# A change to a kernel

A Trainium2 kernel in raw Bass. Each change is traced through the code before it is run; then its result is given, and at the end why.

## The inputs

From the reference program:

~~~python
D_MODEL = 1024
BATCH = 1
SEQ = 256
DEPTH = 2
BLOCK = 128
EPS = 1e-6
ROPE_BASE = 10000.0
MLA_HEADS = 8
MLA_NOPE = 64
MLA_ROPE = 32
MLA_V = 64
MLA_Q_RANK = 384
MLA_KV_RANK = 256
RET_HEADS = 8
RET_DK = 64
RET_DV = 128
SWA_HEADS = 16
SWA_KV_HEADS = 2
SWA_DIM = 64
WINDOW = 128
SB_HEADS = 8
SB_DIM = 64
D_FF = 3584
N_EXPERTS = 8
TOP_K = 2
MOE_BLOCK = 256
AB_SPLITS = (MLA_Q_RANK, MLA_KV_RANK, MLA_ROPE, RET_HEADS * RET_DK, RET_HEADS * RET_DK, RET_HEADS * RET_DV, RET_HEADS * RET_DV)
AB_IN = sum(AB_SPLITS)
AB_MIX = MLA_HEADS * MLA_V + RET_HEADS * RET_DV
CD_SPLITS = (SWA_HEADS * SWA_DIM, SWA_KV_HEADS * SWA_DIM, SWA_KV_HEADS * SWA_DIM, SB_HEADS * SB_DIM, SB_HEADS * SB_DIM, SB_HEADS * SB_DIM)
CD_IN = sum(CD_SPLITS)
CD_MIX = SWA_HEADS * SWA_DIM + SB_HEADS * SB_DIM
kernel_name = "hybrid_mla_retention_swa_stickbreak_moe"
_drawn_inputs = setup_inputs
def setup_inputs(seed: int = 0) -> dict:
    key = jax.random.key(seed)
    ks = iter(jax.random.split(key, 32))
    NE = (DEPTH + 1) // 2
    NO = DEPTH // 2
    def w(shape, fan_in):
        return jax.random.normal(next(ks), shape, jnp.float32) * (fan_in ** -0.5)
    def gain(shape):
        return 1.0 + 0.02 * jax.random.normal(next(ks), shape, jnp.float32)
    return {
        'x': jax.random.normal(next(ks), (BATCH, SEQ, D_MODEL), jnp.float32),
        'ab_norm': gain((NE, D_MODEL)),
        'ab_w_in': w((NE, D_MODEL, AB_IN), D_MODEL),
        'mla_q_norm': gain((NE, MLA_Q_RANK)),
        'mla_w_uq': w((NE, MLA_Q_RANK, MLA_HEADS * (MLA_NOPE + MLA_ROPE)), MLA_Q_RANK),
        'mla_kv_norm': gain((NE, MLA_KV_RANK)),
        'mla_w_ukv': w((NE, MLA_KV_RANK, MLA_HEADS * (MLA_NOPE + MLA_V)), MLA_KV_RANK),
        'ret_gn': gain((NE, RET_HEADS * RET_DV)),
        'ab_w_out': w((NE, AB_MIX, D_MODEL), AB_MIX),
        'ffn_norm': gain((NE, D_MODEL)),
        'ffn_w_gate': w((NE, D_MODEL, D_FF), D_MODEL),
        'ffn_w_up': w((NE, D_MODEL, D_FF), D_MODEL),
        'ffn_w_down': w((NE, D_FF, D_MODEL), D_FF),
        'cd_norm': gain((NO, D_MODEL)),
        'cd_w_in': w((NO, D_MODEL, CD_IN), D_MODEL),
        'swa_sinks': 0.5 * jax.random.normal(next(ks), (NO, SWA_HEADS), jnp.float32),
        'cd_w_out': w((NO, CD_MIX, D_MODEL), CD_MIX),
        'moe_norm': gain((NO, D_MODEL)),
        'moe_router': w((NO, D_MODEL, N_EXPERTS), D_MODEL),
        'moe_w_gate': w((NO, N_EXPERTS, D_MODEL, D_FF), D_MODEL),
        'moe_w_up': w((NO, N_EXPERTS, D_MODEL, D_FF), D_MODEL),
        'moe_w_down': w((NO, N_EXPERTS, D_FF, D_MODEL), D_FF),
        'final_norm': gain((D_MODEL,)),
    }
def setup_inputs(seed=0):
    import zlib
    import numpy as np
    out = dict(_drawn_inputs(seed))
    spreads = {}
    factors = {'mla_q_norm': 8.0,
     'mla_kv_norm': 3.275,
     'ret_gn': 3.955,
     'cd_norm': 3.147,
     'swa_sinks': 26.665,
     'final_norm': 7.989,
     'ffn_norm': 3.0,
     'moe_norm': 4.513}
    for name, (base, spread) in spreads.items():
        noise = np.random.default_rng([zlib.crc32(name.encode()), seed]).standard_normal(out[name].shape)
        drawn = base * np.exp(spread * noise) if base else spread * noise
        out[name] = __import__('jax').numpy.asarray(drawn.astype(out[name].dtype))
    for name, factor in factors.items():
        out[name] = (out[name] * factor).astype(out[name].dtype)
    return out
~~~

## The kernel

This version passes the check below. Parts that the changes do not touch are left out, as marked.

~~~python
from contextlib import ExitStack
import concourse.bass as bass
from concourse import mybir
# ... lines 4 to 9 stand in the diff
P = 128
TB = 2
D = 1024
KD = D // P
EPS = 1e-6
MASKED = -1e30
Q_RANK, KV_RANK, ROPE = 384, 256, 32
# ... lines 17 to 25 left out
KM = MIX // P
FF = 3584
FC = 512
NFC = FF // FC
NE = 8
CAP = 128
IN_CH = 8
UNIT = 1024
NBUF = 4
SLOT = 2048
SLOT_BYTES = SLOT * 4
# ... lines 37 to 39 left out
U_CD_IN = U_FFN + 12 * NFC
CD_UNITS = 22
U_CD_OUT = U_CD_IN + CD_UNITS
U_MOE = U_CD_OUT + KM
MOE_SLOTS = 14
def moe_items():
    items = [("g", 0), ("u", 0)]
    for c in range(1, NFC):
        items += [("g", c), ("u", c), ("d", c - 1)]
    return items + [("d", NFC - 1)]
# ... lines 50 to 56 stand in the diff
    _at += _w
NCONST = _at
FIRST_CONST = CONST_AT["incl"]
def trunk(nc, x, consts, decay_t, ab_w_in, w_uq, w_ukv, ab_w_out, f_gate, f_up, f_down,
          cd_w_in, cd_w_out, router, m_gate, m_up, m_down, moe_gain, final_gain, out):
    with ExitStack() as ctx:
        base = 16640
        def place(name, shape, dt=F32, at=None):
            return nc.alloc_sbuf_tensor_at(name, shape, dt, offset=base + at)[tuple(slice(None) for _ in shape)]
        H_AT, XN_AT, XT_AT, SPLIT_AT = 0, 8192, 16384, 32768
        RING_AT = SPLIT_AT + 32768
        CONST_BYTES = 4 * NCONST
        CONST_OFF = RING_AT + 7 * SLOT_BYTES
        ARENA = CONST_OFF + (CONST_BYTES + 63) // 64 * 64 + 1024
# ... lines 71 to 74 left out
        xn = place("xn", [P, TB, D], at=XN_AT)
# ... lines 76 to 78 left out
        w_hi = place("w_hi", [P, NBUF, UNIT], F32R, at=SPLIT_AT)
# ... lines 80 to 84 left out
        def const(name, a=0, b=None):
            o = CONST_AT[name]
            return cst[:, o + a:o + (CONST_WIDTHS[name] if b is None else b)]
# ... lines 88 to 120 left out
        bv1 = place("bv1", [P, TB, 512], at=L1_AT + 27648)
        sb_sp = [place(f"sb_sp{i}", [P, 384], at=L1_AT + 32768 + 1536 * i) for i in range(3)]
        sb_a = [place(f"sb_a{i}", [P, 384], at=L1_AT + 40960 + 1536 * i) for i in range(3)]
        mixT1_hi = place("mixT1_hi", [P, KM, 256], F32R, at=ARENA)
        mixT1_lo_swa = place("mixT1_lo_swa", [P, 8, 256], F32R, at=XN_AT)
        mixT1_lo_sb = place("mixT1_lo_sb", [P, 4, 256], F32R, at=XT_AT)
# ... lines 127 to 140 stand in the diff
        fgain = place("fgain", [P, D], at=CONST_OFF + 4 * CONST_AT["causal"])
        router_sb = place("router_sb", [P, KD, NE], at=SMALL + 768)
        ss, rms, rstd = small[:, 0:2], small[:, 2:4], small[:, 4:6]
        ss4, rs4, ri4 = small[:, 8:12], small[:, 12:16], small[:, 16:20]
        mx, nm, sm = small[:, 20:52], small[:, 52:84], small[:, 84:116]
        snk, rsm = small[:, 116:148], small[:, 148:180]
        pb = [ctx.enter_context(nc.psum_tensor(f"bank{i}", [P, 512], F32))[:, :] for i in range(8)]
        def sem(name):
            return ctx.enter_context(nc.semaphore(name))
        slot_full = [sem(f"slot_full{s}") for s in range(MOE_SLOTS)]
        hi_ready, split_ready, unit_used = (sem(n) for n in ("hi_ready", "split_ready", "unit_used"))
        dve_step, act_step = sem("dve_step"), sem("act_step")
        tables_in = sem("tables_in")
        consts_in, x_in, decay_in, router_in, gain_in, g_moe_in, rows_scaled, out_done = (
            sem(n) for n in ("consts_in", "x_in", "decay_in", "router_in", "gain_in", "g_moe_in", "rows_scaled",
                             "out_done"))
        sq_done, rms_done, rstd_done, xn_done, xT_banked, xT_hi_done, xT_done, h_done = (
            sem(n) for n in ("sq_done", "rms_done", "rstd_done", "xn_done", "xT_banked", "xT_hi_done",
                             "xT_done", "h_done"))
        proj_done = sem("proj_done")
        mix_done, mixT_banked, mixT_hi_done, mixT_done, outp_banked = (
            sem(n) for n in ("mix_done", "mixT_banked", "mixT_hi_done", "mixT_done", "outp_banked"))
        lat_rms, lat_inverse, lat_banked, latT_done, qkv_banked, qh_done, kvh_done, nope_done, qrope_done, \
            kcat_done, rqk_done, q_banked, k_banked, r_banked, qT_done, kT_done, rT_done, silu_rg = (
                sem(n) for n in ("lat_rms", "lat_inverse", "lat_banked", "latT_done", "qkv_banked", "qh_done",
                                 "kvh_done", "nope_done", "qrope_done", "kcat_done", "rqk_done", "q_banked",
                                 "k_banked", "r_banked", "qT_done", "kT_done", "rT_done", "silu_rg"))
        s_banked, nm_done, exp_done, pT_banked, pT_done, pv_done = (
            sem(n) for n in ("s_banked", "nm_done", "exp_done", "pT_banked", "pT_done", "pv_done"))
        mla_out = sem("mla_out")
        ret_banked, ret_decayed, ret_out, gn_var, gn_sd, gn_out = (
            sem(n) for n in ("ret_banked", "ret_decayed", "ret_out", "gn_var", "gn_sd", "gn_out"))
        f_silu, f_prod, f_hi_done, f_lo_done = (
            sem(n) for n in ("f_silu", "f_prod", "f_hi_done", "f_lo_done"))
        cd_evac, cT_banked, cT_act, cT_dve, p_done = (
            sem(n) for n in ("cd_evac", "cT_banked", "cT_act", "cT_dve", "p_done"))
        z_banked, ln_done, sp_done, acc_banked, t_done, a_done, sb_pv = (
            sem(n) for n in ("z_banked", "ln_done", "sp_done", "acc_banked", "t_done", "a_done",
                             "sb_pv"))
# ... lines 180 to 194 stand in the diff
            def __call__(self, ins):
                self.n += 1
                ins.then_inc(self.sem, 1)
            def settle(self):
                self.eng.wait_ge(self.sem, self.n)
        vs, as_ = Steps(dve_step), Steps(act_step)
        def f32(ap):
            return ap.bitcast(F32)
        def bc(ap, n, at=1):
# ... lines 204 to 206 left out
        def mm3(out_, a_hi, a_lo, b_hi, b_lo, first, last, **kw):
            nc.tensor.matmul(out_, a_hi, b_hi, start=first, stop=False, **kw)
            nc.tensor.matmul(out_, a_hi, b_lo, start=False, stop=False, **kw)
            return nc.tensor.matmul(out_, a_lo, b_hi, start=False, stop=last, **kw)
        def hi_unit(act, src, buf, width, full, unit):
            act.wait_ge(*full)
            act.wait_ge(unit_used, unit + 1)
            nc.scalar.activation(w_hi[:, buf, 0:width], src, ACT.Copy).then_inc(hi_ready, 1)
# ... lines 215 to 218 left out
        class InProj:
# ... lines 220 to 232 left out
            def evac(self, act, i, jj):
                act.wait_ge(unit_used, self.unit0 + 8 * i + 4 * jj + 4 + NBUF)
# ... lines 235 to 264 left out
            def pe(self, pe):
                w = self.width
                with pe.Fori(0, IN_CH // 2) as i:
                    for jj in range(2):
                        pe.wait_ge(proj_done, IN_CH * self.layer + 2 * i + jj + 1)
                        for u in range(4):
# ... lines 271 to 280 left out
                            ins.then_inc(unit_used, 1)
            def load(self, sp, i, jj, half):
                dst = ring[2 * jj + half][:, 0:4 * self.width].rearrange("p (k n) -> p k n", k=4)
                src = self.w[:, half, :, bass.ds(i, 1), jj * self.width:(jj + 1) * self.width].rearrange(
                    "p k a n -> p (k a) n")
                sp.dma_start(dst, src).then_inc(slot_full[2 * jj + half], 16)
# ... lines 287 to 293 left out
        def sums_of_squares(act, use, by_block):
            for tb in range(TB):
                if use:
                    act.wait_ge(h_done, 4 * use - (2 * (1 - tb) if by_block else 0))
                nc.scalar.activation(xn[:, tb, :], h[:, tb, :], ACT.Square,
                                     accum_out=ss[:, tb:tb + 1]).then_inc(sq_done, 1)
            act.wait_ge(sq_done, 2 * use + 2)
            nc.scalar.activation(rms, ss, ACT.Sqrt, bias=const("eps", 0, 1), scale=1.0 / D).then_inc(rms_done, 1)
# ... lines 302 to 304 left out
        def turned_act(act, use, gain, dst):
            for k in range(KD):
                act.wait_ge(xT_banked, 4 * use + k // 2 + 1)
                nc.scalar.activation(dst[:, k, :], norm_bank(use, k), ACT.Copy,
                                     scale=const(gain, k, k + 1)).then_inc(xT_hi_done, 1)
# ... lines 310 to 398 left out
        class Softmax:
# ... lines 400 to 458 left out
            def act_step(self, act, i):
                if i < self.heads:
# ... lines 461 to 464 left out
                    for t, (a, b) in enumerate(((0, P), (P, 384))):
                        nc.scalar.activation(p_sb[i % 2][:, a:b], s_sb[i % 2][:, a:b], ACT.Exp,
                                             bias=nm[:, 2 * i + t:2 * i + t + 1],
                                             accum_out=sm[:, 2 * i + t:2 * i + t + 1]).then_inc(exp_done, 1)
# ... lines 469 to 489 left out
        def l0_act(act):
            act.wait_ge(proj_done, IN_CH + 2)
            for tb in range(TB):
                as_(nc.scalar.activation(mix[:, tb, 0:Q_RANK], proj[:, tb, 0:Q_RANK], ACT.Square,
                                         accum_out=ss4[:, tb:tb + 1]))
                as_(nc.scalar.activation(mix[:, tb, Q_RANK:A_KR], proj[:, tb, A_KV:A_KR], ACT.Square,
                                         accum_out=ss4[:, 2 + tb:3 + tb]))
            as_.settle()
            nc.scalar.activation(rs4[:, 0:2], ss4[:, 0:2], ACT.Sqrt, bias=const("eps", 0, 1),
                                 scale=1.0 / Q_RANK).then_inc(lat_rms, 1)
            nc.scalar.activation(rs4[:, 2:4], ss4[:, 2:4], ACT.Sqrt, bias=const("eps", 0, 1),
                                 scale=1.0 / KV_RANK).then_inc(lat_rms, 1)
# ... lines 502 to 506 left out
            for nh in range(2):
                for tb in range(TB):
                    ins = nc.scalar.activation(qh[:, tb, nh * 384:nh * 384 + 384],
                                               pb[3 + 2 * nh + tb][:, 0:384], ACT.Copy,
                                               scale=ri4[:, tb:tb + 1])
            ins.then_inc(qh_done, 1)
            act.wait_ge(qkv_banked, 2)
            for nh in range(2):
                for tb in range(TB):
                    ins = nc.scalar.activation(kvh[:, tb, nh * 512:nh * 512 + 512],
                                               pb[(7, 0, 1, 2)[2 * nh + tb]], ACT.Copy,
                                               scale=ri4[:, 2 + tb:3 + tb])
# ... lines 519 to 784 left out
        def l1_act(act):
            def evac(c):
                act.wait_ge(unit_used, U_CD_IN + CHUNK_END[c] + NBUF)
                for tb in range(TB):
                    bank, scale = pb[2 * (c % 2) + tb], rstd[:, tb:tb + 1]
# ... lines 790 to 794 left out
                    else:
                        dst = (None, sq1[:, tb, 0:512], sq1[:, tb, 512:1024], bqk1[:, tb, 0:512],
# ... lines 797 to 799 left out
            def cT_out(r, scale):
                act.wait_ge(cT_banked, r + 1)
                b = T_BLOCKS[r]
                nc.scalar.activation(cT[:, b:b + 2, :].rearrange("p b t -> p (b t)"), pb[T_BANKS[r]], ACT.Copy,
                                     scale=scale).then_inc(cT_act, 1)
            def exponentials(i):
# ... lines 806 to 808 left out
                for t, (a, b) in enumerate(((0, 129), (129, 386))):
                    nc.scalar.activation(p_sb1[i % 2][:, a:b], s_sb1[i % 2][:, a:b], ACT.Exp, scale=-1.0,
                                         bias=nm[:, 2 * i + t:2 * i + t + 1],
                                         accum_out=sm[:, 2 * i + t:2 * i + t + 1]).then_inc(exp_done, 1)
# ... lines 813 to 881 left out
                vs(nc.vector.tensor_scalar(s[:, 0:386:385], const("sinks", i, i + 1).to_broadcast([P, 2]), -1.0, None,
                                           ALU.mult))
# ... lines 884 to 907 left out
                nc.vector.tensor_tensor(v, v, bc(const("before"), 2), ALU.mult).then_inc(sp_done, 1)
# ... lines 909 to 946 left out
        def l1_pe(pe):
            def project(d):
# ... lines 949 to 952 left out
                buf = (U_CD_IN + d) % NBUF
# ... lines 954 to 969 left out
            def output(d):
                n, kp = OUT1_ORDER[d - CD_UNITS]
                buf = (U_CD_IN + d) % NBUF
# ... lines 973 to 1106 left out
        def f_load(sp, kind, c, half):
            s = F_SLOT[kind] + half
            if kind == "d":
                dst = ring[s].rearrange("p (k n) -> p k n", k=2)
                src = f_down[0, bass.ds(c * FC + half * 256, 256), :].rearrange("(k p) n -> p k n", p=P)
            else:
                dst = ring[s].rearrange("p (k n) -> p k n", k=4)
# ... lines 1114 to 1116 left out
        def f_hi(act, kind, c, first, units=range(4)):
# ... lines 1118 to 1121 left out
        def f_lo(dve, kind, first, units=range(4)):
# ... lines 1123 to 1154 left out
        def f_round(act, c):
            act.wait_ge(f_prod, 2 * c + 2)
            nc.scalar.activation(fT_last_hi if isinstance(c, int) and c == NFC - 1 else fT_hi, fg, ACT.Copy).then_inc(f_hi_done, 1)
        def f_prod_dve(dve, c, u_end):
            dve.wait_ge(unit_used, u_end + NBUF)
            for b in range(2):
                dve.wait_ge(f_silu, 2 * c + b + 1)
                v = fg[:, 2 * b:2 * b + 2, :].rearrange("p j t -> p (j t)")
                nc.vector.tensor_tensor(v, v, pb[2 + b], ALU.mult).then_inc(f_prod, 1)
# ... lines 1164 to 1184 left out
        def ffn_dve(dve):
# ... lines 1186 to 1204 left out
            dve.wait_ge(unit_used, U_CD_IN + NBUF)
            add_to_h([4, 5, 6, 7], False)
        def ffn_pe(pe):
# ... lines 1208 to 1218 left out
            pe.wait_ge(f_silu, 2 * (NFC - 1))
            f_gate_up(pe, "g", NFC - 1, G_LAST)
            pe.wait_ge(f_lo_done, 2 * NFC)
            f_gate_up(pe, "u", NFC - 1, G_LAST + 4)
            f_down_pe(pe, G_LAST + 8, False, False)
            pe.wait_ge(f_lo_done, 2 * NFC + 2)
# ... lines 1225 to 1227 left out
        UPE = 2 * len(plan)
# ... lines 1229 to 1236 left out
        def m_used(kind, c, q):
            return unit_used, UPE * q + (U_MOE + 4 * items.index((kind, c)) + 4 + NBUF)
        def m_load(sp, m, e):
            kind, c, half = plan[m]
            s = m_slot[m]
            if kind == "d":
                dst = ring[s].rearrange("p (k n) -> p k n", k=2)
                src = m_down[0, bass.ds(e, 1), c * FC + half * 256:c * FC + half * 256 + 256, :].rearrange(
                    "e (k p) n -> p (e k) n", p=P)
            else:
                dst = ring[s].rearrange("p (k n) -> p k n", k=4)
# ... lines 1248 to 1250 left out
            sp.dma_start(dst, src).then_inc(slot_full[s], 16)
# ... lines 1252 to 1258 left out
        def moe_sp(sp, part):
            n, q0 = len(plan), NE * part
# ... lines 1261 to 1268 left out
        def m_units(item):
            n0 = 4 * items.index(item)
            return [(n // 2, n % 2, n, (U_MOE + n) % NBUF) for n in range(n0, n0 + 4)]
        def m_hi(act, item, q, units=slice(0, 4)):
            for m, u, n, buf in m_units(item)[units]:
                hi_unit(act, m_src(m, u), buf, UNIT, m_loaded(m, q), UPE * q + (U_MOE + n))
# ... lines 1275 to 1280 stand in the diff
                                 ACT.Copy).then_inc(gather_hi, 1)
        def gather_dve(dve, r, q):
            dve.wait_ge(gather_hi, 2 * q + (r + 1))
            nc.vector.tensor_tensor(xe_lo[:, 4 * r:4 * r + 4, :].rearrange("p k t -> p (k t)"), pb[2 + r],
                                    f32(xe_hi[:, 4 * r:4 * r + 4, :].rearrange("p k t -> p (k t)")),
                                    ALU.subtract).then_inc(gathered, 1)
        def gather_pe(pe, r):
            for kk in range(4):
                k = 4 * r + kk
                for tb in range(TB):
# ... lines 1291 to 1308 stand in the diff
                act.wait_ge(h_banked, 7 * q + max(c, 1))
# ... lines 1310 to 1344 stand in the diff
            q0 = NE * part
            if part:
                m_hi(act, ("g", 0), q0)
            for r in range(2):
                gather_act(act, r, q0)
            m_hi(act, ("u", 0), q0)
            silu_(0, q0)
            with act.Fori(0, NE - 1) as e:
                expert(e, e + q0, False)
            expert(NE - 1, q0 + NE - 1, True)
        def moe_dve(dve, part):
            def product(c, q):
                dve.wait_ge(*m_used("u", c, q))
                dve.wait_ge(e_silu, 7 * q + (c + 1))
# ... lines 1359 to 1378 stand in the diff
                    m_lo(dve, ("g", c), q)
                    if c == 1:
                        product(0, q)
                    m_lo(dve, ("u", c), q)
                    rest(c - 1, q)
                    if c < LAST:
# ... lines 1385 to 1411 stand in the diff
                m_lo(dve, ("g", 0), q0)
            for r in range(2):
# ... lines 1414 to 1425 stand in the diff
                for m, u, n, buf in m_units((kind, c)):
                    pe.wait_ge(split_ready, UPE * q + (U_MOE + n + 1))
                    for kk in range(2):
                        k = 4 * plan[m][2] + 2 * u + kk
                        w = slice(kk * 512, kk * 512 + 512)
                        ins = mm3(bank, xe_hi[:, k, :], xe_lo[:, k, :], w_hi[:, buf, w], w_lo[:, buf, w],
                                  k == 0, k == KD - 1)
                    ins.then_inc(unit_used, 1)
            def turn(c, q):
                pe.wait_ge(e_prod, 7 * q + (c + 2))
                if c:
                    pe.wait_ge(hT_lo_done, 7 * q + c)
                for j in range(4):
# ... lines 1439 to 1459 stand in the diff
                    nc.tensor.matmul(pb[SC_BANKS[s]], pickT[:, s // 2, :], y_lo[:, w], start=False,
# ... lines 1461 to 1490 stand in the diff
                pe.wait_ge(e_prod, 7 * q + 1)
                gate_up("g", 0, q)
# ... lines 1493 to 1503 stand in the diff
        lg, gt, eq, rank, sel = (rt[:, a:b] for a, b in ((36, 52), (64, 192), (192, 320), (320, 336), (336, 352)))
        lmax, shf, ex, num, den, rden, cmax, pos1 = (
            rt[:, a:b] for a, b in ((352, 354), (356, 372), (372, 388), (388, 404), (404, 406), (406, 408),
                                    (408, 409), (412, 428)))
        def route_pe(pe):
# ... lines 1509 to 1527 left out
        def route_dve(dve):
            for k in range(KD):
                dve.wait_ge(xT_banked, 12 + k // 2 + 1)
                nc.vector.tensor_scalar(xT32[:, k, :], norm_bank(3, k), const("g_moe", k, k + 1), None,
                                        ALU.mult).then_inc(xT_hi_done, 1)
# ... lines 1533 to 1559 left out
            for tb in range(TB):
                nc.vector.scalar_tensor_tensor(out=xn[:, tb, :], in0=h[:, tb, :], scalar=rstd[:, tb:tb + 1],
                                               in1=g_moe_row, op0=ALU.mult, op1=ALU.mult).then_inc(rows_scaled, 1)
# ... lines 1563 to 1573 left out
            m_lo(dve, ("g", 0), 0)
        def gates(dve):
            dve.wait_ge(exp_logits, 1)
            vs(nc.vector.tensor_tensor(num, ex, sel, ALU.mult))
            vs.settle()
            vs(nc.vector.tensor_reduce(den, num.rearrange("p (t e) -> p t e", e=NE), AX, ALU.add))
            vs.settle()
# ... lines 1581 to 1588 stand in the diff
            most = eng.value_load(cnt_i[0:1, 0:1], min_val=0, max_val=256)
            with eng.If(most > CAP):
                body(eng, 1)
        block = ctx.enter_context(nc.Block())
        @block.sync
        def _(sp):
# ... lines 1595 to 1616 left out
            sp.wait_ge(unit_used, U_AB_OUT + NBUF)
# ... lines 1618 to 1660 left out
            sp.wait_ge(unit_used, U_CD_OUT + NBUF)
# ... lines 1662 to 1666 left out
            for s, last in ((4, 5), (5, 6), (6, 8)):
                sp.wait_ge(split_ready, U_CD_OUT + last)
# ... lines 1669 to 1672 left out
            for s, last in ((0, 11), (1, 12)):
                sp.wait_ge(split_ready, U_CD_OUT + last)
# ... lines 1675 to 1679 left out
            sp.dma_start(out[0].rearrange("(b p) d -> p b d", p=P), xn).then_inc(out_done, 16)
            sp.wait_ge(out_done, 16)
        @block.scalar
        def _(act):
            as_.eng = act
            act.wait_ge(x_in, 16)
            act.wait_ge(consts_in, 16)
            turned_act(act, 0, "g_ab", xT_hi)
            ab.hi(act, 0, 0, range(3))
            ab.act(act)
            act.wait_ge(tables_in, 16)
            l0_act(act)
            mix_act(act)
            f_hi(act, "g", 0, U_FFN, range(3))
            sums_of_squares(act, 1, True)
            turned_act(act, 1, "g_ffn", xT_hi)
            ffn_act(act)
            for d in range(3):
                d_hi(act, d)
            turned_act(act, 2, "g_cd", xT_hi)
            l1_act(act)
            route_act(act)
            moe_act(act, 0)
            overflow(act, moe_act)
            act.wait_ge(moe_done, 1)
            for tb in range(TB):
                nc.scalar.activation(xn[:, tb, :], h[:, tb, :], ACT.Square,
# ... lines 1707 to 1712 stand in the diff
            pe.sem_inc(h_banked, 1)
            norm_pe(pe, 0)
            ab.pe(pe)
            pe.wait_ge(tables_in, 16)
            l0_pe(pe)
            mix_pe(pe)
            norm_pe(pe, 1)
            ffn_pe(pe)
            norm_pe(pe, 2)
            l1_pe(pe)
            norm_pe(pe, 3)
            route_pe(pe)
            moe_pe(pe, 0)
            overflow(pe, moe_pe)
        @block.vector
        def _(dve):
            vs.eng = dve
# ... lines 1730 to 1736 stand in the diff
            turned_dve(dve, 0, "g_ab")
            ab.lo(dve, 0, 0, range(3))
            ab.dve(dve)
            dve.wait_ge(tables_in, 16)
            l0_dve(dve)
            mix_dve(dve)
            inverse_rms(dve, 1)
            dve.wait_ge(rstd_done, 2)
            for tb in range(TB):
                nc.vector.tensor_scalar(xn[:, tb, :], h[:, tb, :], rstd[:, tb:tb + 1], None,
                                        ALU.mult).then_inc(xn_done, 1)
            turned_dve(dve, 1, "g_ffn")
            ffn_dve(dve)
            turned_dve(dve, 2, "g_cd")
            l1_dve(dve)
            route_dve(dve)
            moe_dve(dve, 0)
            overflow(dve, moe_dve)
            dve.wait_ge(gain_in, 16)
            dve.sem_inc(moe_done, 1)
            dve.wait_ge(rms_done, 5)
            nc.vector.reciprocal(rstd, rms).then_inc(rstd_done, 1)
            dve.wait_ge(rstd_done, 5)
            for tb in range(TB):
                nc.vector.scalar_tensor_tensor(out=xn[:, tb, :], in0=h[:, tb, :], scalar=rstd[:, tb:tb + 1],
                                               in1=fgain, op0=ALU.mult, op1=ALU.mult).then_inc(xn_done, 1)
def shape_tables(np):
# ... lines 1764 to 1780 left out
    t["cos_m"], t["sin_m"] = rotary(16)
    t["cos_r"], t["sin_r"] = rotary(32)
    diag = np.where(col > row, f(MASKED), f(0))
    zero = np.zeros((P, P), f)
    t["causal"] = np.concatenate([diag, zero, diag], 1)
    d0 = np.where(col > row, f(-MASKED), (row - col).astype(f))
    d1 = np.where(col > row, (row + P - col).astype(f), f(-MASKED))
# ... lines 1788 to 1793 stand in the diff
    t["eps"] = np.full((P, 8), EPS, f)
    lg = np.log1p(-(2.0 ** (-5.0 - np.arange(RET_H))))
    rel = np.arange(256)[None, None, :] - i[:, None, None]
    decay = np.where(rel >= 0, np.exp(lg[None, :, None] * np.maximum(rel, 0)), 0.0) * RET_DK ** -0.5
    return t, decay.astype(f)
def kernel(**inputs):
    import numpy as np
# ... lines 1801 to 1828 left out
~~~

## The check

Each version is built for the chip and then run in the instruction-level simulator with its race detector on. The run must end, and the outputs must be finite and agree with the reference within bounds. A version can fail by a data race, a semaphore race, a deadlock, NaN or inf, wrong values, a read of memory that it has not written, or a refusal by the build. The simulator fills memory that was never written with NaN and refuses most reads of bytes that still belong to an earlier tile. The race detector takes semaphore waits and drains, with what follows from them, as order. Queue order serves between TensorE's matmuls and transposes, except in the row-tile case below; on another engine it does not order a compute instruction's write after an earlier compute instruction's read, whatever the distance. It also counts as data races, when nothing orders them, two engines on one PSUM bank and 32-partition quadrant, reads included; two matmuls from different row tiles of one tiling mode into one bank and quadrant; and two Pool instructions in which different Q7 cores both read or both write the same 16 partitions, the cores being counted from each operand's start partition. A wait on an engine's compute instruction covers its earlier compute instructions. Most reads of SBUF or PSUM bytes last written under another tensor's name are refused, padding included.

## Change 1, to the kernel above

~~~diff
--- before.py
+++ after.py
@@ -4,6 +4,7 @@
 F32 = mybir.dt.float32
 F32R = mybir.dt.float32r
 I32 = mybir.dt.int32
+U32 = mybir.dt.uint32
 ALU = mybir.AluOpType
 ACT = mybir.ActivationFunctionType
 AX = mybir.AxisListType.X
@@ -50,7 +51,7 @@
 CONST_WIDTHS = dict(
     ident=128, g_ab=8, eps=8, incl=128, negones=128, ones=128, before=128, strict=128, iota=256, cos_m=64, sin_m=64,
     cos_r=128, sin_r=128, causal=384, dist=384, sb_neg=384, lower8=64, g_lat=5, g_mix=12,
-    g_ffn=8, g_cd=8, g_one=12, g_moe=8, sinks=16)
+    g_ffn=8, g_cd=8, g_one=12, g_moe=8, sinks=16, tok=2, spare=1)
 CONST_AT, _at = {}, 0
 for _name, _w in CONST_WIDTHS.items():
     CONST_AT[_name] = _at
@@ -127,14 +128,23 @@
         xe_hi = place("xe_hi", [P, KD, CAP], F32R, at=XT_AT)
         xe_lo = place("xe_lo", [P, KD, CAP], F32R, at=XT_AT + 8192)
         eh = [place(f"eh{i}", [P, FC], at=ARENA + 2048 * i) for i in range(2)]
-        hT_hi = place("hT_hi", [P, 4, CAP], F32R, at=ARENA + 4096)
-        hT_lo = place("hT_lo", [P, 4, CAP], F32R, at=ARENA + 6144)
+        hT_hi = [place(f"hT_hi{i}", [P, 4, CAP], F32R, at=(ARENA + 4096, XT_AT + 4096)[i]) for i in range(2)]
+        hT_lo = [place(f"hT_lo{i}", [P, 4, CAP], F32R, at=(ARENA + 6144, XT_AT + 6144)[i]) for i in range(2)]
         g_moe_row = place("g_moe_row", [P, D], at=XT_AT + 12288)
         y_hi = place("y_hi", [P, D], F32R, at=ARENA + 8192)
-        y_lo = place("y_lo", [P, D], F32R, at=XT_AT + 4096)
-        gate_sums = place("gate_sums", [P, 256], at=CONST_OFF + 4 * CONST_AT["cos_m"] // 32 * 32 + 32)
+        y_rows = place("y_rows", [P, D], at=ARENA + 8192)
+        xe_rows = place("xe_rows", [P, D], at=XT_AT + 12288)
+        y_lo = place("y_lo", [P, D], F32R, at=XT_AT + 12288)
         pick = place("pick", [P, TB, CAP], at=ARENA + 12288)
-        pick_g = place("pick_g", [P, TB, CAP], at=ARENA + 13312)
+        tok_gate = place("tok_gate", [P, TB, NE + 1], at=ARENA + 13312)
+        row_from = place("row_from", [P, 1], U32, at=ARENA + 13440)
+        row_next = place("row_next", [P, 1], U32, at=ARENA + 13472)
+        row_to = place("row_to", [P, 1], U32, at=ARENA + 13504)
+        gate_next = place("gate_next", [P, 1], at=ARENA + 13536)
+        place_gate = place("place_gate", [P, 1], at=ARENA + 13568)
+        spare_row = place("spare_row", [P, 1], at=ARENA + 13600)
+        h_rows = nc.dram_tensor("h_rows", (256 + CAP, D), F32).ap()
+        xn_rows = nc.dram_tensor("xn_rows", (256, D), F32).ap()
         pickT = place("pickT", [P, TB, P], F32R, at=ARENA + 14336)
         rt = place("rt", [P, 1024], at=ARENA + 15360)
         cnt_i = place("cnt_i", [P, 2], I32, at=ARENA + 19456)
@@ -180,15 +190,16 @@
         logits_banked, shifted, exp_logits, sel_done, pos_banked, count_done, moe_done = (
             sem(n) for n in ("logits_banked", "shifted", "exp_logits", "sel_done", "pos_banked", "count_done",
                              "moe_done"))
-        pick_done, y_hi_done, pickT_done = (sem(n) for n in ("pick_done", "y_hi_done", "pickT_done"))
-        prep_done, gather_banked, gather_hi, gathered, pgt_banked, pgt_done, e_silu, e_prod, h_banked, \
-            hT_done, hT_lo_done, y_done, sc_banked, sc_done = (
-                sem("e_" + n) for n in ("prep", "gather_banked", "gather_hi", "gathered", "pgt_banked",
-                                        "pgt_done", "silu", "prod", "h_banked", "hT", "hT_lo", "y",
-                                        "sc_banked", "sc_done"))
+        pick_done, y_scaled, pickT_done = (sem(n) for n in ("pick_done", "y_scaled", "pickT_done"))
+        rows_banked, spare_done, rows_done, row_ready, gates_done = (
+            sem(n) for n in ("rows_banked", "spare_done", "rows_done", "row_ready", "gates_done"))
+        h_out, xn_out, rows_in, added, row_free, h_back = (
+            sem(n) for n in ("h_out", "xn_out", "rows_in", "added", "row_free", "h_back"))
+        gather_banked, gather_hi, gathered, pgt_banked, e_silu, e_prod, h_banked, hT_done, hT_lo_done, y_done, \
+            sc_banked, sc_done = (
+                sem("e_" + n) for n in ("gather_banked", "gather_hi", "gathered", "pgt_banked", "silu", "prod",
+                                        "h_banked", "hT", "hT_lo", "y", "sc_banked", "sc_done"))
         posm = rt[:, 0:16].rearrange("p (e t) -> p e t", t=TB)
-        gate = rt[:, 16:32].rearrange("p (e t) -> p e t", t=TB)
-        place_gate = rt[:, 440:441]
         class Steps:
             def __init__(self, sem, eng=None):
                 self.sem, self.n, self.eng = sem, 0, eng
@@ -1275,6 +1286,7 @@
         def m_lo(dve, item, q, units=slice(0, 4)):
             for m, u, n, buf in m_units(item)[units]:
                 lo_unit(dve, m_src(m, u), buf, UNIT, UPE * q + (U_MOE + n))
+        LAST = NFC - 1
         def gather_act(act, r, q):
             act.wait_ge(gather_banked, 2 * q + (r + 1))
             nc.scalar.activation(xe_hi[:, 4 * r:4 * r + 4, :].rearrange("p k t -> p (k t)"), pb[2 + r],
@@ -1291,18 +1303,58 @@
                     ins = nc.tensor.matmul(pb[2 + r][:, kk * P:kk * P + P], xn[:, tb, k * P:k * P + P],
                                            pick[:, tb, :], start=tb == 0, stop=tb == 1)
             ins.then_inc(gather_banked, 1)
+        def turn_rows(pe, r):
+            for kk in range(4):
+                k = 4 * r + kk
+                ins = nc.tensor.transpose(pb[2 + r][:, kk * P:kk * P + P], xe_rows[:, k * P:k * P + P],
+                                          const("ident"))
+            ins.then_inc(gather_banked, 1)
         def one(e):
             return slice(e, e + 1) if isinstance(e, int) else bass.ds(e, 1)
         def prepare_pick(dve, e, part):
             for tb in range(TB):
                 nc.vector.tensor_scalar(pick[:, tb, :], const("iota", CAP * part, CAP * part + CAP),
                                         posm[:, one(e), tb], None, ALU.is_equal).then_inc(pick_done, 1)
-        def prepare_gates(dve, e, part):
+        def rows_pe(pe, q):
+            pe.wait_ge(pick_done, 2 * q + 2)
             for tb in range(TB):
-                nc.vector.tensor_scalar(pick_g[:, tb, :], const("iota", CAP * part, CAP * part + CAP),
-                                        posm[:, one(e), tb], gate[:, one(e), tb], ALU.is_equal,
-                                        ALU.mult).then_inc(prep_done, 1)
-        LAST = NFC - 1
+                ins = nc.tensor.matmul(pb[7][:, 0:NE + 1], pick[:, tb, :], tok_gate[:, tb, :], start=tb == 0,
+                                       stop=tb == 1)
+            ins.then_inc(rows_banked, 1)
+        def rows_dve(dve, e, q, part):
+            dve.wait_ge(rows_banked, q + 1)
+            found = pb[7][:, 0:1]
+            nc.vector.tensor_scalar(spare_row, found, 0.0, const("spare"), ALU.is_equal, ALU.mult).then_inc(spare_done, 1)
+            nc.vector.tensor_scalar(row_from, found, -1.0, 0.0, ALU.add, ALU.max)
+            nc.vector.tensor_copy(gate_next, pb[7][:, one(e + 1)])
+            dve.wait_ge(spare_done, q + 1)
+            nc.vector.scalar_tensor_tensor(out=row_next, in0=found, scalar=-1.0, in1=spare_row, op0=ALU.add,
+                                           op1=ALU.add).then_inc(rows_done, 1)
+        def moe_gp(gp, part):
+            q0 = NE * part
+            if part:
+                gp.wait_ge(sc_done, 4 * part + 4)
+            else:
+                gp.wait_ge(h_done, 4 * 3)
+            gp.dma_start(h_rows[0:256, :].rearrange("(b p) d -> p b d", p=P), h).then_inc(h_out, 16)
+            if not part:
+                gp.wait_ge(rows_scaled, TB)
+                gp.dma_start(xn_rows.rearrange("(b p) d -> p b d", p=P), xn).then_inc(xn_out, 16)
+            for q in range(q0, q0 + NE - 1):
+                gp.wait_ge(rows_done, q + 2)
+                gp.wait_ge(gather_banked, 2 * q + 2)
+                gp.wait_ge(xn_out, 16)
+                gp.indirect_dma_start(out=xe_rows, out_offset=None, in_=xn_rows,
+                                      in_offset=bass.IndirectOffsetOnAxis(ap=row_from, axis=0)).then_inc(rows_in, 16)
+                gp.wait_ge(row_ready, q + 1)
+                gp.wait_ge(y_scaled, 2 * q + 4)
+                gp.wait_ge(h_out, 16 * (part + 1))
+                gp.indirect_dma_start(out=h_rows, out_offset=bass.IndirectOffsetOnAxis(ap=row_to, axis=0),
+                                      in_=y_rows, in_offset=None, compute_op=ALU.add).then_inc(added, 16)
+                gp.wait_ge(added, 16 * (q - part + 1))
+                gp.sem_inc(row_free, 1)
+            gp.dma_start(h, h_rows[0:256, :].rearrange("(b p) d -> p b d", p=P)).then_inc(h_back, 16)
+            gp.wait_ge(h_back, 16 * (part + 1))
         def moe_act(act, part):
             def silu_(c, q):
                 act.wait_ge(*m_used("g", c, q))
@@ -1310,35 +1362,35 @@
                 nc.scalar.activation(eh[c % 2], pb[2 * (c % 2)], ACT.Silu).then_inc(e_silu, 1)
             def turned(c, q):
                 act.wait_ge(h_banked, 7 * q + (c + 2))
-                nc.scalar.activation(hT_hi.rearrange("p j t -> p (j t)"), pb[6], ACT.Copy).then_inc(hT_done, 1)
-            def outputs(q):
+                if c >= 2:
+                    act.wait_ge(*m_used("d", c - 2, q))
+                else:
+                    act.wait_ge(unit_used, UPE * q + (U_MOE + NBUF))
+                nc.scalar.activation(hT_hi[c % 2].rearrange("p j t -> p (j t)"), pb[6], ACT.Copy).then_inc(hT_done, 1)
+            def outputs(q, last):
                 act.wait_ge(*m_used("d", LAST, q))
-                act.wait_ge(sc_done, 4 * q + 4)
-                act.wait_ge(pgt_done, q + 1)
+                act.wait_ge(row_ready, q + 1)
                 for n in range(2):
-                    nc.scalar.activation(y_hi[:, n * 512:n * 512 + 512], pb[4 + n], ACT.Copy,
-                                         scale=place_gate).then_inc(y_hi_done, 1)
+                    dst = y_hi if last else y_rows
+                    nc.scalar.activation(dst[:, n * 512:n * 512 + 512], pb[4 + n], ACT.Copy,
+                                         scale=place_gate).then_inc(y_scaled, 1)
             def expert(e, q, last):
                 for c in range(1, NFC):
                     m_hi(act, ("g", c), q)
                     m_hi(act, ("u", c), q)
                     turned(c - 1, q)
-                    if c == 1:
-                        act.wait_ge(pgt_banked, q + 1)
-                        nc.scalar.activation(gate_sums, pb[7][:, 0:256], ACT.Copy,
-                                             accum_out=place_gate).then_inc(pgt_done, 1)
                     silu_(c, q)
                     m_hi(act, ("d", c - 1), q)
-                m_hi(act, ("d", LAST), q, slice(0, 3))
+                m_hi(act, ("d", LAST), q, slice(0, 2))
                 turned(LAST, q)
-                m_hi(act, ("d", LAST), q, slice(3, 4))
+                m_hi(act, ("d", LAST), q, slice(2, 4))
                 if last:
-                    outputs(q)
+                    outputs(q, True)
                     return
                 for r in range(2):
                     gather_act(act, r, q + 1)
                 m_hi(act, ("g", 0), q + 1, slice(0, 3))
-                outputs(q)
+                outputs(q, False)
                 m_hi(act, ("g", 0), q + 1, slice(3, 4))
                 m_hi(act, ("u", 0), q + 1)
                 silu_(0, q + 1)
@@ -1359,20 +1411,21 @@
                 nc.vector.tensor_tensor(eh[c % 2], eh[c % 2], pb[2 * (c % 2) + 1], ALU.mult).then_inc(e_prod, 1)
             def rest(c, q):
                 dve.wait_ge(hT_done, 7 * q + (c + 1))
-                nc.vector.tensor_tensor(hT_lo.rearrange("p j t -> p (j t)"), pb[6],
-                                        f32(hT_hi.rearrange("p j t -> p (j t)")),
+                nc.vector.tensor_tensor(hT_lo[c % 2].rearrange("p j t -> p (j t)"), pb[6],
+                                        f32(hT_hi[c % 2].rearrange("p j t -> p (j t)")),
                                         ALU.subtract).then_inc(hT_lo_done, 1)
             def outputs_rest(q):
                 for n in range(2):
                     w = slice(n * 512, n * 512 + 512)
-                    dve.wait_ge(y_hi_done, 2 * q + (n + 1))
+                    dve.wait_ge(y_scaled, 2 * q + (n + 3))
                     ins = nc.vector.scalar_tensor_tensor(out=y_lo[:, w], in0=pb[4 + n], scalar=place_gate,
                                                          in1=f32(y_hi[:, w]), op0=ALU.mult, op1=ALU.subtract)
                 ins.then_inc(y_done, 1)
-            def add(q):
+            def add():
+                dve.wait_ge(h_back, 16 * (part + 1))
                 for s in range(4):
                     tb, w = s // 2, slice((s % 2) * 512, (s % 2) * 512 + 512)
-                    dve.wait_ge(sc_banked, 4 * q + (s + 1))
+                    dve.wait_ge(sc_banked, 4 * part + (s + 1))
                     nc.vector.tensor_tensor(h[:, tb, w], h[:, tb, w], pb[SC_BANKS[s]], ALU.add).then_inc(sc_done, 1)
             def expert(e, q, last):
                 for c in range(1, NFC):
@@ -1385,27 +1438,33 @@
                         m_lo(dve, ("d", c - 1), q)
                         product(c, q)
                     if c == 1:
-                        dve.wait_ge(pgt_done, q + 1)
-                        nc.vector.tensor_scalar(pickT.rearrange("p b t -> p (b t)"), pb[7][:, 0:256], 0.0, None,
-                                                ALU.is_gt).then_inc(pickT_done, 1)
-                    if c == 1 and not last:
-                        prepare_pick(dve, e + 1, part)
-                        prepare_gates(dve, e + 1, part)
+                        if last:
+                            dve.wait_ge(pgt_banked, part + 1)
+                            nc.vector.tensor_scalar(pickT.rearrange("p b t -> p (b t)"), pb[7][:, 0:256], 0.0, None,
+                                                    ALU.is_gt).then_inc(pickT_done, 1)
+                        else:
+                            prepare_pick(dve, e + 1, part)
+                    if c == 2:
+                        dve.wait_ge(row_free, q + (1 - part))
+                        nc.vector.tensor_copy(place_gate, gate_next)
+                        nc.vector.tensor_copy(row_to, row_next).then_inc(row_ready, 1)
+                    if c == 3 and not last:
+                        dve.wait_ge(row_ready, q + 1)
+                        rows_dve(dve, e + 1, q + 1, part)
                 m_lo(dve, ("d", LAST - 1), q, slice(0, 3))
                 product(LAST, q)
                 m_lo(dve, ("d", LAST - 1), q, slice(3, 4))
-                m_lo(dve, ("d", LAST), q, slice(0, 3))
+                m_lo(dve, ("d", LAST), q, slice(0, 2))
                 rest(LAST, q)
-                m_lo(dve, ("d", LAST), q, slice(3, 4))
-                if not last:
-                    for r in range(2):
-                        gather_dve(dve, r, q + 1)
-                    m_lo(dve, ("g", 0), q + 1, slice(0, 3))
-                outputs_rest(q)
-                if not last:
-                    m_lo(dve, ("g", 0), q + 1, slice(3, 4))
-                    m_lo(dve, ("u", 0), q + 1)
-                add(q)
+                m_lo(dve, ("d", LAST), q, slice(2, 4))
+                if last:
+                    outputs_rest(q)
+                    add()
+                    return
+                for r in range(2):
+                    gather_dve(dve, r, q + 1)
+                m_lo(dve, ("g", 0), q + 1)
+                m_lo(dve, ("u", 0), q + 1)
             q0 = NE * part
             if part:
                 prepare_pick(dve, 0, part)
@@ -1414,12 +1473,12 @@
                 gather_dve(dve, r, q0)
             if not part:
                 gates(dve)
-            prepare_gates(dve, 0, part)
             m_lo(dve, ("u", 0), q0)
+            rows_dve(dve, 0, q0, part)
             with dve.Fori(0, NE - 1) as e:
                 expert(e, e + q0, False)
             expert(NE - 1, q0 + NE - 1, True)
-            dve.wait_ge(sc_done, 4 * (q0 + NE) + 4)
+            dve.wait_ge(sc_done, 4 * part + 8)
         def moe_pe(pe, part):
             def gate_up(kind, c, q):
                 bank = pb[2 * (c % 2) + (kind == "u")]
@@ -1439,21 +1498,21 @@
                     ins = nc.tensor.transpose(pb[6][:, j * P:j * P + P], eh[c % 2][:, j * P:j * P + P],
                                               const("ident"))
                 ins.then_inc(h_banked, 1)
-            def down(c, q):
+            def down(c, q, units=slice(0, 4)):
                 pe.wait_ge(hT_lo_done, 7 * q + (c + 1))
                 if c == 0:
-                    pe.wait_ge(y_done, q + 1)
-                for m, u, n, buf in m_units(("d", c)):
+                    pe.wait_ge(y_scaled, 2 * q + 2)
+                for m, u, n, buf in m_units(("d", c))[units]:
                     t = 2 * plan[m][2] + u
                     pe.wait_ge(split_ready, UPE * q + (U_MOE + n + 1))
                     for nn in range(2):
                         w = slice(nn * 512, nn * 512 + 512)
-                        ins = mm3(pb[4 + nn], hT_hi[:, t, :], hT_lo[:, t, :], w_hi[:, buf, w],
+                        ins = mm3(pb[4 + nn], hT_hi[c % 2][:, t, :], hT_lo[c % 2][:, t, :], w_hi[:, buf, w],
                                   w_lo[:, buf, w], c == 0 and t == 0, c == LAST and t == 3)
                     ins.then_inc(unit_used, 1)
-            def scatter(q):
-                pe.wait_ge(y_done, q + 2)
-                pe.wait_ge(pickT_done, q + 1)
+            def scatter():
+                pe.wait_ge(y_done, part + 1)
+                pe.wait_ge(pickT_done, part + 1)
                 for s in range(4):
                     w = slice((s % 2) * 512, (s % 2) * 512 + 512)
                     nc.tensor.matmul(pb[SC_BANKS[s]], pickT[:, s // 2, :], y_hi[:, w], start=True, stop=False)
@@ -1461,30 +1520,33 @@
                                      stop=True).then_inc(sc_banked, 1)
             def expert(q, last):
                 for c in range(1, NFC):
-                    if c == 1:
-                        pe.wait_ge(sc_done, 4 * q + 4)
                     pe.wait_ge(e_prod, 7 * q + c)
                     gate_up("g", c, q)
                     turn(c - 1, q)
-                    if c == 1:
-                        pe.wait_ge(prep_done, 2 * q + 2)
+                    if c == 1 and last:
+                        pe.wait_ge(rows_done, q + 1)
+                        pe.wait_ge(pick_done, 2 * q + 2)
                         for tb in range(TB):
-                            ins = nc.tensor.transpose(pb[7][:, tb * P:tb * P + P], pick_g[:, tb, :],
-                                                      const("ident"))
+                            ins = nc.tensor.transpose(pb[7][:, tb * P:tb * P + P], pick[:, tb, :], const("ident"))
                         ins.then_inc(pgt_banked, 1)
+                    if c == 2 and not last:
+                        pe.wait_ge(rows_done, q + 1)
+                        rows_pe(pe, q + 1)
                     gate_up("u", c, q)
-                    down(c - 1, q)
+                    if c < LAST:
+                        down(c - 1, q)
+                down(LAST - 1, q, slice(0, 2))
                 turn(LAST, q)
+                down(LAST - 1, q, slice(2, 4))
                 if last:
                     down(LAST, q)
-                    scatter(q)
+                    scatter()
                     return
-                pe.wait_ge(pick_done, 2 * q + 4)
+                pe.wait_ge(rows_in, 16 * (q + (1 - part)))
                 for r in range(2):
-                    gather_pe(pe, r)
+                    turn_rows(pe, r)
                 down(LAST, q)
                 first(q + 1)
-                scatter(q)
                 gate_up("u", 0, q + 1)
             def first(q):
                 pe.wait_ge(gathered, 2 * q + 2)
@@ -1493,11 +1555,15 @@
             q0 = NE * part
             pe.wait_ge(rows_scaled, TB)
             pe.wait_ge(pick_done, 2 * q0 + 2)
-            pe.wait_ge(sc_done, 4 * q0 + 4)
+            pe.wait_ge(sc_done, 4 * part + 4)
+            if part:
+                pe.wait_ge(y_done, part)
             for r in range(2):
                 gather_pe(pe, r)
             first(q0)
             gate_up("u", 0, q0)
+            pe.wait_ge(gates_done, 1)
+            rows_pe(pe, q0)
             with pe.Fori(0, NE - 1) as e:
                 expert(e + q0, False)
             expert(q0 + NE - 1, True)
@@ -1581,8 +1647,9 @@
             vs(nc.vector.reciprocal(rden, den))
             vs.settle()
             for tb in range(TB):
-                vs(nc.vector.tensor_scalar(gate[:, 0:NE, tb], num[:, tb * NE:tb * NE + NE], rden[:, tb:tb + 1],
-                                           None, ALU.mult))
+                vs(nc.vector.tensor_scalar(tok_gate[:, tb, 1:NE + 1], num[:, tb * NE:tb * NE + NE],
+                                           rden[:, tb:tb + 1], None, ALU.mult))
+            nc.vector.tensor_copy(tok_gate[:, :, 0], const("tok")).then_inc(gates_done, 1)
             vs.settle()
         def overflow(eng, body):
             eng.wait_ge(count_done, 1)
@@ -1707,6 +1774,10 @@
                                      accum_out=ss[:, tb:tb + 1]).then_inc(sq_done, 1)
             act.wait_ge(sq_done, 10)
             nc.scalar.activation(rms, ss, ACT.Sqrt, bias=const("eps", 0, 1), scale=1.0 / D).then_inc(rms_done, 1)
+        @block.gpsimd
+        def _(gp):
+            moe_gp(gp, 0)
+            overflow(gp, moe_gp)
         @block.tensor
         def _(pe):
             pe.sem_inc(unit_used, NBUF)
@@ -1730,7 +1801,8 @@
             dve.sem_inc(f_lo_done, 2)
             dve.sem_inc(e_prod, 1)
             dve.sem_inc(sc_done, 4)
-            dve.sem_inc(y_done, 1)
+            dve.sem_inc(y_scaled, 2)
+            dve.sem_inc(row_free, 1)
             dve.sem_inc(proj_done, 2)
             dve.wait_ge(x_in, 16)
             dve.wait_ge(consts_in, 16)
@@ -1788,6 +1860,8 @@
     t["dist"] = np.concatenate([d0, d1, d0], 1)
     neg = np.where(row >= col, f(MASKED), f(0))
     t["sb_neg"] = np.concatenate([neg, zero, neg], 1)
+    t["tok"] = np.stack([i + 1, i + P + 1], 1).astype(f)
+    t["spare"] = (i + 257).astype(f)[:, None]
     e = np.arange(8)
     t["lower8"] = np.broadcast_to((e[None, :] < e[:, None]).astype(f).reshape(1, 64), (P, 64))
     t["g_one"] = np.ones((P, KM), f)
~~~

### Trace

1. The diff, in order.
 - `U32` is added. Constants `tok=2` and `spare=1` go at the end of the table.
 - `hT_hi` and `hT_lo` become pairs, with index 1 at XT_AT+4096 and XT_AT+6144.
 - `xe_rows` and `y_lo` sit at XT_AT+12288. `y_rows` aliases `y_hi`.
 - New small tiles lie at ARENA+13312 to 13604. Two DRAM tensors are new: `h_rows` (384 rows) and `xn_rows` (256 rows).
 - Semaphores are exchanged. `rows_pe` uses bank 7, and `rows_dve` makes the indices and the gate.
 - `moe_gp` gathers and scatter-adds by indirect DMA.
 - ACT, DVE and PE expert loops are reordered. The matrix scatter remains for the last expert only.
 - `gates` writes `tok_gate`. Initial increments become `y_scaled` 2 and `row_free` 1.

2. Space and table. The widths sum to 2709 before and 2712 after. That is 10836 and 10848 bytes, and both round up to 10880, so ARENA does not move. `tok_gate` takes 72 bytes from 13312; the later tiles end at 13604, below `pickT` at 14336. In XT: `xe_hi` 0..4096, `hT_hi[1]` ..6144, `hT_lo[1]` ..8192, `xe_lo` ..12288, `xe_rows` ..16384. None of these live together on the same bytes.

3. Is `tok_gate` written before `rows_pe(0)`? `gates` fills columns 1..8 and then column 0 with `.then_inc(gates_done, 1)`, and PE has `pe.wait_ge(gates_done, 1)`. DVE issues `gates`, then the u0 rounding, then `rows_dve`, while PE does u0 and then the wait, so neither blocks the other. The row matmul gives `found` = token+1, or 0 for an empty place.

4. `rows_dve` operands: each instruction has one PSUM input, SBUF outputs of 4 bytes, and legal scalars. `spare_row` is read after `dve.wait_ge(spare_done, q + 1)`, with one increment per call (q=8 meets 9 after eight in part 0). Could the next call overwrite `spare_row` under its reader? It first waits `rows_banked`, which PE posts only after `pe.wait_ge(rows_done, q + 1)`. That closes both the spare tile and bank 7.

5. Are `gate_next` and `row_next` read at c==2 after completion? No direct wait stands there. `product(2,q)` comes just before and waits for the u2 units. PE issues those after its `rows_done, q+1` wait at c==2. For the last expert that wait is at c==1. The read is ordered. The overwrite at c==3 follows `dve.wait_ge(row_ready, q + 1)`.

6. `row_free` by hand: starts at 1. q=0 waits 1; q=1 waits 2, posted after the add of q=0; q=7 waits 8 = 1+7. Part 1: q=8 waits 8, q=9 waits 9, q=15 waits 15 = 8+7. `added` waits 16 at q=0, 112 at q=6 and 128 at q=8, the eighth DMA. `rows_in` waits 16, 112 and 128 likewise. The counts agree.

7. Does `place_gate` change under a reader? `row_free` q+1 stands behind `y_scaled` 2(q-1)+4, hence behind ACT's scaling of expert q-1. After q=7 the DVE reader is covered by `y_done`, PE's scatter and `sc_banked`. `y_rows` is rewritten only after `row_ready`, itself behind the finished add.

8. hT pairs. `turned(2)` waits `m_used("d", 0)`; `turned(6)` waits d4; c=0 and c=1 wait UPE*q+U_MOE+NBUF, meaning all of the previous expert. Each waits for the last reader of its slot.

9. The changed tail. PE runs u6, d5 units 0-1, turn(6), d5 units 2-3, then d6. ACT needs d5 units 0-1 used before d6 units 0-1, then waits for turn(6). DVE performs product(6) before d5 unit 3, so turn(6) does not wait on anything behind itself. `turn_rows` then needs `rows_in` 16(q+1); the gather started after `rows_done` q+2 at c==3. No cycle appears. Banks 2 and 3 were last read by silu_(5) and product(5), covered by `e_prod`.

10. Banks 4 and 5: PE waits `y_scaled` 2q+2 before down(0), and part 1 adds `y_done`. The `SC_BANKS` values are not printed; scatter comes after all products, `pickT_done` and `y_done`. `sc_done` goes 4, 8, 12 and matches 4*part+4 and 4*part+8.

11. `row_from` and `xe_rows`. The gather DMA waits `rows_done` q+2 and `gather_banked` 2q+2, so indices are complete and old rows have been turned. The next index write lies behind `gather_hi`, hence behind `rows_in`. Empty places read row 0 of `xn_rows`, which is written and finite; their gate is 0.

12. The scatter-add. `row_next` for an empty place is 0 - 1 + (i+257) = i+256, within 384 rows, and unique per partition. The Trainium skill's DMA page requires unique destinations in one accumulating DMA, and these are. It also says an accumulate reads its destination and writes it later, so the next question is who writes rows 256..383 first.

13. The only writes of `h_rows` before the adds are `gp.dma_start(h_rows[0:256, :]...` and its part 1 repeat. Rows 256..383 come from `nc.dram_tensor("h_rows", (256 + CAP, D), F32)` and receive nothing else. With 256 tokens and two choices each over 8 experts, the average load is 64 of 128 places, so empty places are certain. At q=0 the first `compute_op=ALU.add` therefore reads unwritten rows. By the check's account those bytes hold NaN, and NaN + 0 stays NaN in the spare row. The copy back takes only `h_rows[0:256, :]`, so `h` itself stays clean.

14. Remaining: `h` goes out behind `h_done` 12, the add waits `h_out`, and the DVE `add()` waits `h_back`. `xn` is copied before its tail rewrite, through `rows_in` and PE. The Pool overflow branch waits `count_done`. These hold.

15. Weighing. Ordering, counts and aliases come out consistent. The one place without a closing line is the read-modify-write of `h_rows` rows 256..383, met at the first expert's scatter-add on every schedule. Its NaN reaches no output, so a pass remains possible if the accumulate's destination read is not inspected. By the stated check, the forecast is a read of never-written memory, with NaN on the way as its other face.

Verdict before the run: it reads memory that it has not written, or goes out of bounds (chance of passing: 46 in 100).

### Result

The version passed the check. It also gave the right result on a Trainium2 chip.

## Why change 1 passed

A near version failed with a data race:

~~~text
RaceCondition: Single-core race (core 0)
READ(spare_row_139) without proper synchronization with prior op WRITE(spare_row_139) which is DVE instruction #736, but this READ is only synchronized with DVE instructions through #729.
Prior Instruction I-10801 : DVE TensorScalarPtr wait:S[rows_banked]>=R[DVE_tmp_10798] out=[dt.float32@spare_row_139_set:[[1, 128], [1, 1]]] in=[dt.float32@bank7_set:[[512, 128], [1, 1]], 0, dt.float32@cst_70_set+2711:[[2712, 128], [1, 1]]] op0=AluOpType.is_equal reverse0=False op1=AluOpType.mult reverse1=False apply_transpose=False is_tensor_scalar_addr=False is_scalar_tensor_tensor=False is_tensor_tensor_scan=False negate_second_output=False  update:S[dve_step]++1
[cut]
~~~

From that version to this one:

~~~diff
--- before.py
+++ after.py
@@ -192,6 +192,6 @@
                              "moe_done"))
         pick_done, y_scaled, pickT_done = (sem(n) for n in ("pick_done", "y_scaled", "pickT_done"))
-        rows_banked, rows_done, row_ready, gates_done = (
-            sem(n) for n in ("rows_banked", "rows_done", "row_ready", "gates_done"))
+        rows_banked, spare_done, rows_done, row_ready, gates_done = (
+            sem(n) for n in ("rows_banked", "spare_done", "rows_done", "row_ready", "gates_done"))
         h_out, xn_out, rows_in, added, row_free, h_back = (
             sem(n) for n in ("h_out", "xn_out", "rows_in", "added", "row_free", "h_back"))
@@ -1325,8 +1325,8 @@
             dve.wait_ge(rows_banked, q + 1)
             found = pb[7][:, 0:1]
-            vs(nc.vector.tensor_scalar(spare_row, found, 0.0, const("spare"), ALU.is_equal, ALU.mult))
-            vs(nc.vector.tensor_scalar(row_from, found, -1.0, 0.0, ALU.add, ALU.max))
-            vs(nc.vector.tensor_copy(gate_next, pb[7][:, one(e + 1)]))
-            vs.settle()
+            nc.vector.tensor_scalar(spare_row, found, 0.0, const("spare"), ALU.is_equal, ALU.mult).then_inc(spare_done, 1)
+            nc.vector.tensor_scalar(row_from, found, -1.0, 0.0, ALU.add, ALU.max)
+            nc.vector.tensor_copy(gate_next, pb[7][:, one(e + 1)])
+            dve.wait_ge(spare_done, q + 1)
             nc.vector.scalar_tensor_tensor(out=row_next, in0=found, scalar=-1.0, in1=spare_row, op0=ALU.add,
                                            op1=ALU.add).then_inc(rows_done, 1)
@@ -1447,8 +1447,7 @@
                     if c == 2:
                         dve.wait_ge(row_free, q + (1 - part))
-                        vs(nc.vector.tensor_copy(place_gate, gate_next))
+                        nc.vector.tensor_copy(place_gate, gate_next)
                         nc.vector.tensor_copy(row_to, row_next).then_inc(row_ready, 1)
                     if c == 3 and not last:
-                        vs.settle()
                         dve.wait_ge(row_ready, q + 1)
                         rows_dve(dve, e + 1, q + 1, part)
~~~

The easiest place to break is inside `rows_dve`. DVE writes `spare_row`, then reads it as `in1` of the instruction that makes `row_next`.

`dve.wait_ge(spare_done, q + 1)` holds the read. Each call posts one increment and the target follows `q`, so it is exact on every trip: 1 at q=0, 8 at q=7, 9 at q=8.

The near version used `vs(...)` and `vs.settle()`. `Steps` counts in a Python attribute, and `self.eng.wait_ge(self.sem, self.n)` fixes a constant when the `dve.Fori` body is traced. The semaphore `dve_step` keeps rising at run time, so from the second trip the constant is already met and the wait orders nothing.

The message fits. The write I-10801 updates `dve_step`, its `rows_banked` wait uses a register, and the read is synchronized only through #729 while the write is #736. The trip is likely a later one; the message does not number it, and the reading instruction is cut.

The deciding rule is the checker's: an ordered read needs a covering wait or an explicit drain. The Vector page also says program order alone does not make a same-engine read-after-write safe, but it reports that one intervening DVE op removes its measured stale read, and two stand here. The near version on a chip is not run.

The trace in hindsight. Step 13 went wrong. It took "`h_rows` rows 256..383" as a read that the checker refuses, assuming without support that the destination read of an accumulating DMA is inspected like an operand read. The run shows no refusal; why is not shown. The lines of steps 12 and 13 rightly argued the other way on values: an empty place adds only to row i+256, and only `h_rows[0:256, :]` is copied back, so whatever lies in the spare rows never reaches `h`.

Step 13 was wrong to call empty places certain at q=0. An average of 64 does not prove that. Only 512 choices over 7 × 128 = 896 places makes some empty place certain among the seven scatter-adds. Step 15 repeats the overclaim.

Step 4 found the right wait and counted it correctly, but did not ask why a build-time `settle` would not serve inside the loop. Step 2 left `y_lo` out of the shared bytes with `xe_rows`; the order through `gather_banked` and PE keeps them apart.

To carry over. When a wait guards a write and read on one engine inside a runtime loop, check that its target advances with the trip, since a Python counter gives a constant. When unwritten bytes are touched only by an accumulating DMA in spare rows of a float32 DRAM tensor, as here, follow whether those rows are ever copied back before forecasting a failure.
